# A change to a kernel

A Trainium2 kernel in raw Bass. Each change is traced through the code before it is run; then its result is given, and at the end why.

## The inputs

From the reference program:

~~~python
D_MODEL = 1024
BATCH = 1
SEQ = 512
DEPTH = 2
N_MIXERS = 4
D_FF = 2816
NORM_EPS = 1e-6
N_SUBLAYERS = 3
N_ADA = 3 * N_SUBLAYERS
POOL_WINDOWS = (2, 4, 8, 16)
POOL_GROUP = D_MODEL // len(POOL_WINDOWS)
POOL_MAX_W = max(POOL_WINDOWS)
FOX_HEADS = 16
FOX_HEAD_DIM = D_MODEL // FOX_HEADS
FOX_BLOCK = 128
S5_GROUP = 16
S5_GROUPS = D_MODEL // S5_GROUP
S5_STATE = 64
S5_DT_MIN = 1e-3
S5_DT_MAX = 1e-1
CONV_WIDTH = 3
LAYERS_PER_MIXER = tuple(len(range(m, DEPTH, N_MIXERS)) for m in range(N_MIXERS))
HEAD_DIM = 64
A_HEADS = 8
B_HEADS = 4
DILATED_CONFIGS = ((128, 1), (512, 4), (2048, 16))
MAX_WINDOW = 2048
Q_BLOCK = 128
A_WIDTH = A_HEADS * HEAD_DIM
B_QK_WIDTH = B_HEADS * 2 * HEAD_DIM
B_V_WIDTH = B_HEADS * 2 * HEAD_DIM
ATTN_IN = 3 * A_WIDTH + 2 * B_QK_WIDTH + B_V_WIDTH
ATTN_OUT = A_WIDTH + B_V_WIDTH
ATTN_SPLITS = (A_WIDTH, 2 * A_WIDTH, 3 * A_WIDTH, 3 * A_WIDTH + B_QK_WIDTH, 3 * A_WIDTH + 2 * B_QK_WIDTH)
LRU_WIDTH = D_MODEL
LRU_BLOCKS = 8
def setup_inputs(seed=0):
    out = dict(first_inputs(seed))
    for name, value in second_inputs(seed + 1).items():
        if name != "x":
            out[name + "_2"] = value
    return out
def setup_inputs(seed=0):
    import zlib
    import numpy as np
    out = dict(_drawn_inputs(seed))
    spreads = {}
    factors = {'norm_g': 3.893,
     'pool_scale': 3.228,
     'fox_q_gain': 8.0,
     'fox_k_gain': 8.0,
     'attn_norm_2': 3.626,
     'a_q_norm_2': 32.708,
     'a_k_norm_2': 40.372,
     'b_q_norm_2': 7.292,
     'b_k_norm_2': 7.352,
     'b_sub_norm_2': 157.857,
     'b_lam_q1_2': 32.448,
     'b_lam_k1_2': 200.0,
     'rec_norm_2': 20.439,
     'rec_conv_b_2': 13.783,
     'rec_gate_a_b_2': 58.646,
     'rec_gate_x_b_2': 57.278,
     'ffn_norm_2': 18.45,
     'ffn_conv_b_2': 31.924}
    for name, (base, spread) in spreads.items():
        noise = np.random.default_rng([zlib.crc32(name.encode()), seed]).standard_normal(out[name].shape)
        drawn = base * np.exp(spread * noise) if base else spread * noise
        out[name] = __import__('jax').numpy.asarray(drawn.astype(out[name].dtype))
    for name, factor in factors.items():
        out[name] = (out[name] * factor).astype(out[name].dtype)
    return out
~~~

## The kernel

This version passes the check below. Parts that the changes do not touch are left out, as marked.

~~~python
from contextlib import ExitStack, nullcontext
import numpy as np
import concourse.bass as bass
from concourse import mybir
F32, F32R, BF16, I32 = mybir.dt.float32, mybir.dt.float32r, mybir.dt.bfloat16, mybir.dt.int32
ALU = mybir.AluOpType
ACT = mybir.ActivationFunctionType
S, D, KT = 512, 1024, 8
DFF, FFN2 = 2816, 3072
NSUB = 6
ADA = 3 * D
EPS = 1e-6
# ... lines 13 to 19 left out
BLOCKS = [(kt, qt) for kt in range(4) for qt in range(kt, 4)]
# ... lines 21 to 29 left out
SUM_SLOT = 3
# ... lines 31 to 38 left out
_COLS = [("adab", NSUB * 24), ("ng", NSUB * KT), ("cond", KT), ("pscale", KT), ("attn_norm", KT), ("rec_norm", KT),
# ... lines 40 to 56 left out
def cols(h):
    return slice(0, S) if h is None else slice(HALF * h, HALF * h + HALF)
# ... lines 59 to 124 left out
    for st, after in zip(plan, plan[1:] + [None]):
# ... lines 126 to 129 left out
def build(nc, A, out, upto=None):
    plan, NCH = make_plan(upto)
    ctx = ExitStack()
    with ctx:
# ... lines 134 to 152 left out
        with ExitStack() as temps:
            WK = sb("WK", [128, 4, S], F32, temps)
            SG = sb("SG", [128, 2, S], F32, temps)
            PR = sb("PR", [128, 2, S], F32, temps)
# ... lines 157 to 159 left out
        TBa = sb("TBa", [128, 2, 1280])
        TBb = sb("TBb", [128, 1280])
        par = sb("par", [128, NCOL])
        ident = sb("ident", [128, 128])
# ... lines 164 to 170 left out
        st4 = sb("st4", [128, 6, 4])
# ... lines 172 to 175 left out
        Z = sb("Z", [128, 4, 4])
        rz = sb("rz", [128, 4, 4])
# ... lines 178 to 180 left out
        QB = arena[:, 0:4096].rearrange("p (k t) -> p k t", k=KT)
        KB = arena[:, 4096:8192].rearrange("p (k t) -> p k t", k=KT)
        VB = arena[:, 8192:12288].rearrange("p (k c) -> p k c", k=4)
        XIN = QB.rearrange("p k t -> p (k t)").rearrange("p (a c) -> p a c", a=4)
# ... lines 185 to 188 left out
        ada_tiles = [acc[:, 1, 1024:2048], acc[:, 1, 2048:3072], piece[:, 0:1024]]
        accf = acc[:, :, :].rearrange("p a c -> p (a c)")
        SP_ = accf[:, 0:5120].rearrange("p (s c) -> p s c", s=4)
        OT = accf[:, 5120:6144].rearrange("p (s q w) -> p s q w", s=2, q=4)
        OT_flat = lambda pair: OT[:, pair % 2, :, :].rearrange("p q w -> p (q w)")
        TB = [TBb[:, :], piece[:, 0:1280], TBa[:, 0, :], TBa[:, 1, :]]
        SQ_JUNK = piece[:, 1280:1536].bitcast(BF16).rearrange("p (q w) -> p q w", q=4)
        ZT = arena[:, 0:4096].rearrange("p (a c) -> p a c", a=4)
        acc_tiles = acc[:, :, :].rearrange("p a c -> p (a c)").rearrange("p (k t) -> p k t", k=12)
        spare_tiles = piece[:, :].rearrange("p (k t) -> p k t", k=3)
        def lru_r(t):
            o = (4096 if t < 4 else 10240) + 512 * (t % 4)
            return arena[:, o:o + 512]
        def lru_i(t):
            return acc_tiles[:, t, :]
        def lru_t(t):
            if t >= 6:
                return bands[:, 512 * (t % 2):512 * (t % 2) + 512]
            return (SG, PR, HT)[t // 2][:, t % 2, :]
        def lru_a(t):
            return arena[:, 512 * (t - 2):512 * (t - 2) + 512] if 2 <= t < 6 else spare_tiles[:, t % 2, :]
        XOUT = acc_tiles[:, 0:8, :].rearrange("p k t -> p (k t)").rearrange("p (a c) -> p a c", a=4)
        lru_x = spare_tiles[:, 2, :]
        def gelu_at(i):
            return acc_tiles[:, 8:12, :] if i == 0 else WK[:, :, :]
        PS = [ctx.enter_context(nc.psum_tensor(f"PS{i}", [128, 4, 512], F32)) for i in range(2)]
        def plain(fox, i):
            return fox or i >= COMBINED
        def tile_of(fox, i):
            return i if fox else SECOND[i]
        def before(pair, a, b):
            n = min(max(pair - PAIRS, 0), COMBINED)
            return a * (pair - n) + b * n
        def t_rounds(fox, i):
# ... lines 223 to 228 stand in the diff
        raw_full = [sem(f"raw_full{r}") for r in range(RING)]
        ada0_in = [sem(f"ada0_in{i}") for i in range(8)]
        ada_in = [sem(f"ada_in{i}") for i in range(ADA_RING)]
        bias_in = [sem(f"bias_in{i}") for i in range(4)]
        hi_done, lo_done, chunk_used, bank_free = (sem(n) for n in (
            "hi_done", "lo_done", "chunk_used", "bank_free"))
        ident_in, cond_in, mods_in, rest_in, bands_in = (sem(n) for n in (
            "ident_in", "cond_in", "mods_in", "rest_in", "bands_in"))
        x_in = [sem(f"x_in{i}") for i in range(2)]
        ones_done, identb_done, bonesr_done, first_squares, x_copied, root_kept = (sem(n) for n in (
            "ones_done", "identb_done", "bonesr_done", "first_squares", "x_copied", "root_kept"))
        x_copied_vec, x_copied_late = (sem(n) for n in ("x_copied_vec", "x_copied_late"))
        cond_act, cond_wide, cond_done, ada0_step, ada_step = (sem(n) for n in (
            "cond_act", "cond_wide", "cond_done", "ada0_step", "ada_step"))
        xt_done, x_ready, sq_ready, sq_added, sq_used, mean_ready = (sem(n) for n in (
            "xt_done", "x_ready", "sq_ready", "sq_added", "sq_used", "mean_ready"))
        tile_done = sem("tile_done")
        seed_ready, root_ready, rb_ready = (sem(n) for n in (
            "seed_ready", "root_ready", "rb_ready"))
        ht_done, hh_done, h_ready, vec_step, act_step = (sem(n) for n in (
            "ht_done", "hh_done", "h_ready", "vec_step", "act_step"))
        gate_act, act_hi, a_ready, conv_base, tap_done, prod = (sem(n) for n in (
            "gate_act", "act_hi", "a_ready", "conv_base", "tap_done", "prod"))
        qk_square, qk_stat, qk_var, qk_root, qk_done, v_half = (sem(n) for n in (
            "qk_square", "qk_stat", "qk_var", "qk_root", "qk_done", "v_half"))
        qk_hi, qk_lo, f_read, f_wide = (sem(n) for n in ("qk_hi", "qk_lo", "f_read", "f_wide"))
        f_neg, f_exp, f_log, cum_done, cum_out = (sem(n) for n in (
            "f_neg", "f_exp", "f_log", "cum_done", "cum_out"))
        score_done, s_ready, p_ready, tr_done, pt_act, pt_vec = (sem(n) for n in (
            "score_done", "s_ready", "p_ready", "tr_done", "pt_act", "pt_vec"))
        pv_done, pv_read, sub_normed, o_turned, o_hi, o_ready = (sem(n) for n in (
            "pv_done", "pv_read", "sub_normed", "o_turned", "o_hi", "o_ready"))
        bias_masked, rz_ready, combined, sub_summed, rz_spread, rz_copied = (sem(n) for n in (
            "bias_masked", "rz_ready", "combined", "sub_summed", "rz_spread", "rz_copied"))
# ... lines 263 to 281 left out
        def root_bank(ps, h):
            return ps[:, 2 + h, 0:HALF] if h is not None else ps[:, 2:4, 0:HALF]
        def P(name, i=0, n=1):
            c = COL[name] + i
            return par[:, c:c + n]
        def attn_scales(fox):
            return [0, 0, 1, 1] if fox else [2, 3, 4, 5]
        def qk_dst(fox, i):
            if fox:
                return (QB if i < 2 else KB)[:, 4 * (i % 2):4 * (i % 2) + 4, :]
            return (QB if i % 2 == 0 else KB)[:, 4 * (i // 2):4 * (i // 2) + 4, :]
        block = ctx.enter_context(nc.Block())
        @block.sync
        def _(sp):
            x_rows = A["x"].rearrange("b (a p) c -> p (b a) c", p=128)
            nmod = COL["cond"]
            sp.dma_start(P("cond", 0, KT), A["params"][:, nmod:nmod + KT]).then_inc(cond_in, 16)
            sp.dma_start(ident[:, :], A["ident"]).then_inc(ident_in, 16)
# ... lines 300 to 302 left out
            def load(c, slot):
                sp.dma_start(raw[:, slot, :], A["stream"][c, :, :]).then_inc(raw_full[slot], 16)
# ... lines 305 to 344 left out
        def _(pl):
# ... lines 346 to 356 left out
            for st in plan:
                if st["kind"] == "attend":
                    if st["fox"]:
                        pl.wait_ge(rest_in, 48)
                        pl.wait_ge(cum_done, 1)
                        for qt in range(4):
                            pl.dma_start(negcum[:, SEG[qt]:SEG[qt + 1]], HT[0:HEADS, 0, 0:128 * (qt + 1)]).then_inc(cum_out, 16)
                        pl.wait_ge(cum_out, 64)
                    for i in range(PAIRS):
# ... lines 366 to 370 left out
                        for u in range(2):
                            h, slot = 2 * tile_of(st["fox"], i) + u, 2 * (pair % 2) + u
                            if st["fox"]:
                                pl.dma_start(TB[slot], negcum[h:h + 1, :].broadcast_to((128, SEG[4]))).then_inc(bias_in[slot], 16)
                            else:
                                table = h if h < 8 else 8 + (h - 8) // 2
                                pl.dma_start(TB[slot], A["alibi"][table, :, :]).then_inc(bias_in[slot], 16)
                        for u in range(2) if st["fox"] else ():
                            slot = 2 * (pair % 2) + u
                            pl.wait_ge(bias_in[slot], 16 * (i // 2 + 1))
                            for qt in range(4):
                                diagonal = TB[slot][:, SEG[qt + 1] - 128:SEG[qt + 1]]
# ... lines 383 to 409 left out
        def _(act):
# ... lines 411 to 426 left out
            F(P("cond", 0, KT), P("cond", 0, KT), ACT.Silu).then_inc(cond_act, 1)
            act.wait_ge(ones_done, 1)
            F(st4[:, 5, :], ones[:, 0:4], ACT.Abs_reciprocal_sqrt)
            act.wait_ge(ident_in, 16)
            F(identb[:, :], ident[:, :], ACT.Copy).then_inc(identb_done, 1)
# ... lines 432 to 441 left out
            def first_square(a, i):
                F(WK[:, a, :] if i == 0 else (WK[:, 2, :], SH0)[a], XIN[:, a, 512 * i:512 * i + 512], ACT.Square,
                  accum_out=st4[:, 3 + i, a:a + 1]).then_inc(first_squares, 1)
            def square(nm, k, h=None):
# ... lines 446 to 452 left out
                slot = (i - 1) % 3 if i >= 1 and k else SUM_SLOT
                F(WK[:, slot, cols(h)], X[:, k, cols(h)], ACT.Square).then_inc(sq_ready, 1)
            def seed(nm, h):
                act.wait_ge(mean_ready, norm_at(nm, h))
                a = slice(2 * h, 2 * h + 2) if nm["n"] else slice(0, 4)
                F(st4[:, 1, a], st4[:, 0, a], ACT.Abs_reciprocal_sqrt).then_inc(seed_ready, 1)
# ... lines 459 to 498 left out
            def pair_exp(pair, i, rounds):
                n = 0
                for rnd, qts in enumerate(ROUNDS):
                    for u in range(2):
                        for qt in qts:
# ... lines 504 to 506 left out
                            slot = 2 * (pair % 2) + u
                            act.wait_ge(s_ready, 8 * pair + n)
                            if n == 1 and pair >= 2:
                                act.wait_ge(rz_ready, pair - 1)
                            seg = SP_[:, slot, SEG[qt]:SEG[qt + 1]]
                            F(seg, seg, ACT.Exp, bias=NM[:, slot, qt:qt + 1], scale=-1.0,
                              accum_out=Z[:, slot, qt:qt + 1]).then_inc(p_ready, 1)
            def turned_copies(pair, i, fox, g):
# ... lines 515 to 517 left out
                for r, (bank, mine) in enumerate(t_rounds(fox, i)):
                    n = min(4, 10 * (1 + plain(fox, i)) - m)
                    if mine:
                        act.wait_ge(tr_done, before(pair, 5, 3) + r + 1)
                        F(PTS[:, m:m + n, :], attend_bank(bank, g)[:, 0:128 * n], ACT.Copy).then_inc(pt_act, 1)
                    m += n
            def hidden_group(st, e, g, c_end, cv, j, dt, it):
# ... lines 525 to 543 left out
                F(dst, PR[:, :, :], ACT.Copy).then_inc(act_hi, 1)
            for st in plan:
# ... lines 546 to 625 left out
                elif kind == "attproj":
# ... lines 627 to 629 left out
                    for i in range(4):
# ... lines 631 to 651 left out
                        for p in range(2):
# ... lines 653 to 656 left out
                            F(PR[:, :, :], SG[:, :, :], ACT.Abs_reciprocal_sqrt).then_inc(qk_root, 1)
# ... lines 658 to 673 left out
                elif kind == "attend":
                    p0, fox = st["a"] // 2, st["fox"]
                    for i in range(2, PAIRS + 2):
                        if i < PAIRS:
                            pair_exp(p0 + i, i, (0,))
                        if plain(fox, i - 2):
# ... lines 680 to 682 left out
                            F(OT_flat(p0 + i - 2), attend_bank(7, g), ACT.Copy).then_inc(rz_copied, 1)
                        if i < PAIRS:
                            pair_exp(p0 + i, i, (1,))
                        if 4 <= i < 4 + COMBINED and not fox:
                            act.wait_ge(o_turned, i - 4 + 1)
                            F(HH[:, SECOND[i - 4], :], attend_bank(TURN_BANK, g), ACT.Copy, scale=gains[:, 6:7]).then_inc(o_hi, 1)
# ... lines 689 to 694 left out
                        if plain(fox, i - 2):
                            F(HH[:, tile_of(fox, i - 2), :], OT_flat(b), ACT.Copy).then_inc(o_hi, 1)
                        else:
# ... lines 698 to 701 left out
                            for qt in range(4):
                                F(SQ_JUNK[:, qt, :], OT[:, b % 2, qt, :], ACT.Square, accum_out=SZ[:, b % 2, qt:qt + 1])\
                                    .then_inc(sub_summed, 1)
                elif kind == "rec":
# ... lines 706 to 727 left out
                    def sigmoids(t0, half):
                        for t in (t0, t0 + 1):
                            ps, b = PS[(g0 + half) % 2], 2 * (t % 2)
                            F(lru_r(t), ps[:, b, :], ACT.Sigmoid, bias=P("gbias", 2 * t)).then_inc(gates_done, 1)
                            F(lru_i(t), ps[:, b + 1, :], ACT.Sigmoid, bias=P("gbias", 2 * t + 1)).then_inc(gates_done, 1)
# ... lines 733 to 812 left out
        def _(dve):
# ... lines 814 to 837 left out
            def log1p_half(w, e, z, p):
                link(TS(z, e, 2.0, None, ALU.add))
                link(nc.vector.reciprocal(z, z))
# ... lines 841 to 848 left out
            def late_constants():
                dve.wait_ge(rest_in, 48)
                link(TS(sp4[:, 0, :], P("aparam", 0, KT), -1.0, None, ALU.mult))
                link(TS(sp4[:, 6, :], sp4[:, 0, :], 0.0, None, ALU.max))
                TT(sp4[:, 0, :], sp4[:, 0, :], P("aparam", 0, KT), ALU.min).then_inc(sp_neg, 1)
                link(nc.vector.tensor_tensor_reduce(WK[:, 0, 0:64], P("lam", 0, 64), P("lam", 64, 64), 1.0, 0.0,
                                                    ALU.mult, ALU.add, lam[:, 0:1]))
                nc.vector.tensor_tensor_reduce(WK[:, 0, 64:128], P("lam", 128, 64), P("lam", 192, 64), 1.0, 0.0,
                                               ALU.mult, ALU.add, lam[:, 1:2]).then_inc(lam_dot, 1)
                for i, (nm, f) in enumerate([("fq", 0.125), ("fk", 1.0), ("aq", 0.125), ("ak", 1.0), ("bq", 0.125),
                                             ("bk", 1.0), ("bsub", 1.0 - 0.2)]):
                    TS(gains[:, i:i + 1], P(nm), f, None, ALU.mult)
# ... lines 861 to 883 left out
            def ada0_done(k):
                dve.wait_ge(ada0_step, 2 * k + 2)
                shift, scale = mod[:, 0, k:k + 1], mod[:, 0, 8 + k:9 + k]
                TT(shift, shift, P("adab", k), ALU.add)
                link(STT(scale, scale, scale0[:, k:k + 1], P("ng", k), ALU.add, ALU.mult))
            def first_square(a, i):
                junk = (SG if i == 0 else PR)[:, a % 2, :]
                src = XIN[:, a, 512 * i:512 * i + 512]
                nc.vector.tensor_tensor_reduce(junk, src, src, 1.0, 0.0, ALU.mult, ALU.add,
                                               st4[:, 3 + i, a:a + 1]).then_inc(first_squares, 1)
            def first_mean(nm):
                dve.wait_ge(first_squares, 8)
                link(TT(st4[:, 0, :], st4[:, 3, :], st4[:, 4, :], ALU.add))
                TS(st4[:, 0, :], st4[:, 0, :], 1.0 / D, EPS, ALU.mult, ALU.add).then_inc(mean_ready, 1)
# ... lines 898 to 924 left out
            def norm_mean(nm, h):
                dve.wait_ge(sq_used, norm_at(nm, h) - 1)
                a, ps = slice(2 * h, 2 * h + 2), PS[nm["g"] % 2]
                TS(st4[:, 0, a], ps[:, 2 + h, STAT + a.start:STAT + a.stop], 1.0 / D, EPS, ALU.mult, ALU.add)\
                    .then_inc(mean_ready, 1)
            def norm_root(nm, h):
                a = slice(2 * h, 2 * h + 2) if nm["n"] else slice(0, 4)
                v, y, t_ = st4[:, 0, a], st4[:, 1, a], st4[:, 2, a]
# ... lines 933 to 936 left out
            def h_scale(nm, j):
                (k, h), s = h_parts(nm)[j], nm["s"]
                gain = mod[:, s, 8 + k:9 + k] if s is not None else P(nm["gain"], nm["gcol"] + k)
# ... lines 940 to 1004 left out
            def modulation(s):
                lo = 16 if s == 0 else 0
                link(TT(mod[:, s, lo:24], mod[:, s, lo:24], P("adab", 24 * s + lo, 24 - lo), ALU.add))
                if s:
                    link(STT(mod[:, s, 8:16], mod[:, s, 8:16], 1.0, P("ng", KT * s, KT), ALU.add, ALU.mult))
# ... lines 1010 to 1012 left out
                if s == 1:
                    link(TT(gate, gate, P("pscale", 0, KT), ALU.mult))
# ... lines 1015 to 1024 left out
                    if by_chunk:
                        dve.wait_ge(chunk_used, c + n)
                    else:
                        dve.wait_ge(tile_done, st["td"] + n)
                    x, p = X[:, k, cols(h)], PS[g % 2][:, k - 4, cols(h)]
                    if gate is None:
                        ins = TT(x, p, x, ALU.add)
                    else:
                        ins = STT(x, p, gate[:, k:k + 1], x, ALU.mult, ALU.add)
                    ins.then_inc(bank_free if k == 7 and h != 0 else x_ready, 1)
                for t in range(st["full"]):
                    split_until(c + chunks_to(nt, t) + RING - 1)
                    add_x(4 + t)
                    for k in (1, 2, 3, 4) if t == 0 else (4 + t,):
                        add_square(nm, k)
                norm_head(nm, add_x)
            def pair_scores(pair, i, fox, g, rounds):
                if 0 in rounds and i >= 2:
                    dve.wait_ge(tr_done, before(pair - 1, 5, 3))
                for rnd, qts in enumerate(ROUNDS):
                    for u in range(2) if rnd in rounds else ():
                        slot = 2 * (pair % 2) + u
                        if rnd == 0 and fox:
                            dve.wait_ge(bias_masked, 2 * pair + u + 1)
                        elif rnd == 0:
                            dve.wait_ge(bias_in[slot], 16 * (4 + i // 2 + 1))
                        dve.wait_ge(score_done, 6 * pair + 2 * rnd + u + 1)
                        for qt in qts:
                            w, o = 128 * (qt + 1), (128 if qt == 2 else 0)
                            nc.vector.tensor_tensor_reduce(
                                SP_[:, slot, SEG[qt]:SEG[qt + 1]], attend_bank(u + 2 * (rnd == 1), g)[:, o:o + w],
                                TB[slot][:, SEG[qt]:SEG[qt + 1]], -1.0, 3e38,
                                ALU.add, ALU.min, NM[:, slot, qt:qt + 1]).then_inc(s_ready, 1)
            def pair_sums(pair, i, fox):
# ... lines 1059 to 1065 stand in the diff
                TT(rz[:, slot + 1, :], rz[:, slot + 1, :], Z[:, slot, :], ALU.mult).then_inc(rz_ready, 1)
                dve.wait_ge(rz_ready, pair + 1)
                for qt in (3, 2, 1, 0):
                    first, second = (SP_[:, slot + u, SEG[qt]:SEG[qt + 1]] for u in range(2))
                    STT(first, second, rz[:, slot + 1, qt:qt + 1], first, ALU.mult, ALU.add).then_inc(combined, 1)
            def turned_copies(pair, i, fox, g):
                if pair >= 1:
                    dve.wait_ge(pv_done, pair)
                m = 0
                for r, (bank, on_act) in enumerate(t_rounds(fox, i)):
                    n = min(4, 10 * (1 + plain(fox, i)) - m)
                    if not on_act:
                        dve.wait_ge(tr_done, before(pair, 5, 3) + r + 1)
                        nc.vector.tensor_copy(PTS[:, m:m + n, :], attend_bank(bank, g)[:, 0:128 * n]).then_inc(pt_vec, 1)
                    m += n
            def hidden_group(st, e, g, cv, j, dt, it):
                dve.wait_ge(a_ready, e + 1 + it * 2)
                if st["conv"] is None:
                    dve.wait_ge(gate_act, e + 1 + it * 2)
                    TT(PR[:, :, :], SG[:, :, :], PS[g % 2][:, 2:4, :], ALU.mult).then_inc(bank_free, 1)
                else:
                    for tap in (1, 0):
                        sh = 2 - tap
                        for t in range(4):
                            col = COL["ffnconv"] + ((st["conv"] * 12 + j) * 4 + t) * 4 + tap
                            w = par[:, col:col + 1] if isinstance(it, int) else par[:, bass.ds(it * 32 + col, 1)]
                            dve.wait_ge(conv_base if tap else tap_done, 4 * cv + t + 1 + it * 8)
                            y = WK[:, t, sh:S]
                            ins = STT(y, PS[g % 2][:, t, 0:S - sh], w, y, ALU.mult, ALU.add)
                            if tap:
                                ins.then_inc(tap_done, 1)
                            elif t == 3:
                                ins.then_inc(bank_free, 1)
                    dve.wait_ge(gate_act, e + 1 + it * 2)
                    TT(PR[:, :, :], SG[:, :, :], WK[:, 2:4, :], ALU.mult).then_inc(prod, 1)
# ... lines 1101 to 1103 left out
                TT(dst, PR[:, :, :], hi.bitcast(F32), ALU.subtract).then_inc(a_ready, 1)
            for st in plan:
                kind, c, g = st["kind"], st["c"], st["g"]
                if kind == "start":
# ... lines 1108 to 1118 left out
                    link(TS(scale0[:, :], P("adab", KT, KT), 1.0, None, ALU.add))
# ... lines 1120 to 1236 left out
                elif kind == "attproj":
                    for i in range(4):
                        c += 4
                        if st["fox"] and i == 0:
# ... lines 1241 to 1247 left out
                            m, p, mn = accf[0:HEADS, 5120:5632], SG[0:HEADS, 0, :], PR[0:HEADS, 0, :]
                            link(TS(mn, PS[(g + 1) % 2][0:HEADS, 0, :], P("bf")[0:HEADS, :], None, ALU.add))
# ... lines 1250 to 1258 left out
                            nc.vector.tensor_tensor_scan(HT[0:HEADS, 0, :], ones[0:HEADS, 0:1].broadcast_to((HEADS, S)), p,
# ... lines 1260 to 1267 left out
                        for p in range(2):
# ... lines 1269 to 1272 left out
                            y, t = PR[:, :, :], WK[:, 2 * p:2 * p + 2, :]
# ... lines 1274 to 1298 left out
                elif kind == "attend":
                    p0, fox = st["a"] // 2, st["fox"]
                    for i in range(2, PAIRS + 2):
# ... lines 1302 to 1311 left out
                        if plain(fox, i - 2):
                            o = OT_flat(b)
                            dve.wait_ge(rz_copied, before(b + 1, 1, 0))
                            TT(o, attend_bank(6, g), o, ALU.mult).then_inc(pv_read, 1)
                        else:
                            if i >= 4:
                                dve.wait_ge(o_turned, i - 3)
                            TT(OT[:, b % 2, :, :], attend_bank(6, g).rearrange("p (q w) -> p q w", q=4),
                               rz[:, 2 * (b % 2), :].unsqueeze(2).broadcast_to((128, 4, 128)), ALU.mult)\
# ... lines 1321 to 1323 left out
                        if 3 <= i and not plain(fox, i - 3):
# ... lines 1325 to 1327 left out
                            TT(ot, ot, RS[:, b % 2, :].unsqueeze(2).broadcast_to((128, 4, 128)), ALU.mult)\
                                .then_inc(sub_normed, 1)
                        if 4 <= i < 4 + COMBINED and not fox:
                            k = SECOND[i - 4]
                            dve.wait_ge(o_hi, p0 + FINISHED[fox][i - 4])
                            STT(HL[:, k, :], attend_bank(TURN_BANK, g), gains[:, 6:7], HH[:, k, :].bitcast(F32),
# ... lines 1334 to 1336 left out
                        if plain(fox, i - 2):
                            k = tile_of(fox, i - 2)
# ... lines 1339 to 1449 left out
        def _(pe):
            MM = nc.tensor.matmul
            def unit(c, half, g, operands, first, last, dc=0, swap=False, lo_after=None, signal=None, after_halves=False):
# ... lines 1453 to 1457 left out
                if lo_after:
                    for j in range(4):
                        MM(PS[g % 2][:, j, :], weights(wh, j), operands(j)[0], start=first, stop=False)
                        MM(PS[g % 2][:, j, :], weights(wl, j), operands(j)[0], start=False, stop=False)
                    pe.wait_ge(*lo_after)
                    for j in range(4):
                        mm = MM(PS[g % 2][:, j, :], weights(wh, j), operands(j)[1], start=False, stop=last)
                else:
                    for j in range(4):
                        xh, xl = operands(j)
                        if swap:
                            w = slice(512 * half, 512 * half + 512)
# ... lines 1470 to 1472 left out
                        for i, (l, x) in enumerate(trio):
                            mm = MM(PS[g % 2][:, j, :], l, x, start=(first and i == 0), stop=(last and i == 2),
                                    skip_group_check=after_halves)
# ... lines 1476 to 1497 left out
            def halved_units(c, g, nm, inserts, skip_after):
                ps, m = PS[g % 2], nm["m"]
                for h in range(2):
                    for k in range(m):
# ... lines 1502 to 1510 left out
                        if first:
                            pe.wait_ge(x_ready, nm["x"])
                            for j in range(4):
                                if j == 3:
                                    pe.wait_ge(bank_free, g - 1)
                                MM(ps[:, j, cols(h)], weights(wh, j), hh, start=True, stop=False, skip_group_check=True)
                                MM(ps[:, j, cols(h)], weights(wl, j), hh, start=False, stop=False, skip_group_check=True)
                        pe.wait_ge(h_ready, at_)
                        for j in range(4):
                            o = ps[:, j, cols(h)]
                            mm = MM(o, weights(wh, j), hl, start=False, stop=False, skip_group_check=True)
                            if not first:
                                MM(o, weights(wh, j), hh, start=False, stop=False, skip_group_check=True)
                                mm = MM(o, weights(wl, j), hh, start=False, stop=False, skip_group_check=True)
# ... lines 1525 to 1532 left out
            def keep_busy(g, n):
                for _ in range(n):
                    MM(PS[g % 2][:, 1, :], identb[:, :], identb[:, :].unsqueeze(1).broadcast_to((128, 4, 128)),
                       start=True, stop=True, skip_group_check=True)
            def square_sums(nm, h):
                ps = PS[nm["g"] % 2]
                pe.wait_ge(sq_added, nm["sa"] + x_parts(nm).index((7, h)))
                for a in (2 * h, 2 * h + 1):
                    mm = MM(ps[:, 2 + h, STAT + a:STAT + a + 1], WK[:, SUM_SLOT, 128 * a:128 * a + 128], ones[:, 0:1],
                            start=True, stop=True, skip_group_check=True)
                mm.then_inc(sq_used, 1)
            def first_pair(c, g, nm):
                def part(u, r, k, w, x, start, stop):
                    for j in range(4):
                        o = 512 * (k % 2) + 128 * j
                        mm = MM(PS[(g + u) % 2][:, j, :], w[:, r, o:o + 128], x[:, k, :], start=start, stop=stop)
                    return mm
                def high(u, k):
                    cc = c + 2 * (k // 2) + u
                    pe.wait_ge(hi_done, cc + 1)
                    part(u, cc % RING, k, wh, HH, k == 0, False)
                    pe.wait_ge(lo_done, cc + 1)
                    part(u, cc % RING, k, wl, HH, False, False)
                def low(u, k):
                    cc = c + 2 * (k // 2) + u
                    pe.wait_ge(h_ready, nm["h"] + k + 1)
                    mm = part(u, cc % RING, k, wh, HL, False, k == KT - 1)
                    if k % 2:
                        mm.then_inc(chunk_used, 1)
                for k in range(KT):
                    pe.wait_ge(hh_done, nm["h"] + k + 1)
                    high(0, k)
                    if k == KT - 1:
                        low(0, k)
                    if k == 0:
                        pe.wait_ge(x_copied_late, 4)
                    high(1, k)
                    if k < KT - 1:
                        low(0, k)
                    low(1, k)
            def spread_root(nm, h):
                ps, halves = PS[nm["g"] % 2], (h,) if nm["n"] else (0, 1)
# ... lines 1575 to 1582 stand in the diff
                    pe.wait_ge(out_rows, 1)
                else:
                    pe.wait_ge(bank_free, g - 1)
                for a in range(4):
                    for k in range(4):
                        mm = nc.tensor.transpose(PS[g % 2][:, a, 128 * k:128 * k + 128],
                                                 X[:, 4 * half + k, 128 * a:128 * a + 128], ident[:, :])
                mm.then_inc(xt_done, 1)
            def last_rows(st, c, g, nt):
                pe.wait_ge(bank_free, g - 1)
                for k in range(nt):
                    r, w = (c + k // 2) % RING, slice(512 * (k % 2), 512 * (k % 2) + 512)
                    if k % 2 == 0:
                        pe.wait_ge(lo_done, c + k // 2 + 1)
                    for a in range(4):
                        t = slice(128 * a, 128 * a + 128)
                        for i, (l, x) in enumerate(((AH[:, k, t], wh[:, r, w]), (AH[:, k, t], wl[:, r, w]),
                                                    (AL[:, k, t], wh[:, r, w]))):
                            mm = MM(PS[g % 2][:, a, :], l, x, start=(k == 0 and i == 0), stop=(k == nt - 1 and i == 2))
                        if k == nt - 1:
                            mm.then_inc(tile_done, 1)
                    if k % 2 and k < nt - 1:
                        mm.then_inc(chunk_used, 1)
                    if k == 4:
                        turn_back(g + 1, 0)
                    if k == 8:
                        turn_back(g + 1, 1)
            def tilewise(st, c, g, nt, operand, ready=None):
                nm, behind = st["next"], 0
                order, signals, _ = tail_signals(nt, st["full"])
                pe.wait_ge(bank_free, g - 1)
                for t, h in order:
                    if h == 1:
                        pe.wait_ge(x_ready, x_count(nm, x_parts(nm).index((4 + t, 0))))
                    for k in range(nt):
# ... lines 1618 to 1620 left out
                            pe.wait_ge(lo_done, c + b // 8 + 1)
                        if h == 1 and behind == 6:
                            pe.wait_ge(bank_free, nm["g"] - 1)
                            square_sums(nm, 0)
                        if h == 1 and behind == 11:
                            spread_root(nm, 0)
                        behind += h == 1
                        if ready and k == 0:
                            pe.wait_ge(*ready(t))
                        xh, xl = (x[:, cols(h)] for x in operand(t, k))
                        w = slice(128 * (b % 8), 128 * (b % 8) + 128)
                        for i, (l, x) in enumerate(((wh[:, r, w], xh), (wh[:, r, w], xl), (wl[:, r, w], xh))):
                            mm = MM(PS[g % 2][:, t, cols(h)], l, x, start=(k == 0 and i == 0),
                                    stop=(k == nt - 1 and i == 2), skip_group_check=True)
                        if b % 8 == 7 and h != 0:
                            mm.then_inc(chunk_used, 1)
                    if nm and not signals[t, h][0]:
                        mm.then_inc(tile_done, 1)
            def score_mms(pair, k, g, rounds):
                for rnd, qts in enumerate(ROUNDS):
                    for qt in qts if rnd in rounds else ():
                        w, o = 128 * (qt + 1), (128 if qt == 2 else 0)
                        for u in range(2):
                            rows = slice(64 * u, 64 * u + 64)
                            mm = MM(attend_bank(u + 2 * (rnd == 1), g)[:, o:o + w], QB[rows, k, 128 * qt:128 * qt + 128],
                                    KB[rows, k, 0:w], start=True, stop=True, skip_group_check=True)
                            if qt == qts[-1]:
                                mm.then_inc(score_done, 1)
            def value_mms(pair, i, fox, g):
                bank, slot, col = attend_bank(6, g), 2 * (pair % 2), 128 * tile_of(fox, i)
                pe.wait_ge(pt_act, before(pair + 1, 2, 2))
                if plain(fox, i):
                    pe.wait_ge(rz_ready, pair + 1)
# ... lines 1654 to 1663 stand in the diff
                    for kt in range(4):
                        for u in range(2):
                            at_, n = 10 * u + KT_AT[kt], 4 - kt
                            mm = MM(bank[64 * u:64 * u + 64, 128 * kt:512], VB[:, kt, col + 64 * u:col + 64 * u + 64],
                               PTS[:, at_:at_ + n, :].rearrange("p n q -> p (n q)"), start=(kt == 0), stop=(kt == 3),
                               skip_group_check=True)
                else:
                    for qt in range(4):
                        for kt in range(qt + 1):
                            mm = MM(bank[:, 128 * qt:128 * qt + 128], PTS[:, KT_AT[kt] + qt - kt, :], VB[:, kt, col:col + 128],
                                    start=(kt == 0), stop=(kt == qt), skip_group_check=True)
                mm.then_inc(pv_done, 1)
            def transposes(pair, i, fox, g):
                if plain(fox, i):
                    pe.wait_ge(p_ready, 8 * pair + 8)
                    blocks = [(u, kt, qt) for u in range(2) for kt, qt in BLOCKS]
                else:
                    pe.wait_ge(combined, 4 * (i + 1))
                    blocks = [(0, kt, qt) for kt, qt in BLOCKS]
                for r, (bank, _) in enumerate(t_rounds(fox, i)):
                    if bank == 6 and r < 3 and pair >= 1:
                        pe.wait_ge(pv_read, pair)
                    if r == 4 and fox:
                        pe.wait_ge(pt_act, before(pair, 2, 2) + 1)
                    if r == 3 and not fox:
                        pe.wait_ge(pt_act, before(pair, 2, 2) + 1)
                    if r == 4 and not fox:
                        pe.wait_ge(pt_vec, before(pair, 3, 1) + 1)
                    for m, (u, kt, qt) in enumerate(blocks[4 * r:4 * r + 4]):
                        mm = nc.tensor.transpose(attend_bank(bank, g)[:, 128 * m:128 * m + 128],
                                                 SP_[:, 2 * (pair % 2) + u, SEG[qt] + 128 * kt:SEG[qt] + 128 * kt + 128],
                                                 ident[:, :])
                    mm.then_inc(tr_done, 1)
            def turn_pair(pair, i, fox, g):
                pe.wait_ge(sub_normed, i + 1)
                if i:
                    pe.wait_ge(o_ready, KT - 1 + FINISHED[fox][i - 1])
                for qt in range(4):
                    mm = nc.tensor.transpose(attend_bank(TURN_BANK, g)[:, 128 * qt:128 * qt + 128],
                                             OT[:, pair % 2, qt, :], ident[:, :])
                mm.then_inc(o_turned, 1)
            def h_tile(k, j):
                return HH[:, k, :], HL[:, k, :]
            def a_tile(k, j):
                return AH[:, k, :], AL[:, k, :]
            for st in plan:
                kind, c, g, n = st["kind"], st["c"], st["g"], st["n"]
                h_ready_at = lambda k: [(h_ready, st["h"] - KT + k + 1)]
                nm = plan[plan.index(st) - 1] if kind in ("ffn", "attproj", "rec", "poolmix") else None
                if kind == "start":
                    pe.wait_ge(ident_in, 16)
# ... lines 1715 to 1722 stand in the diff
                            pe.wait_ge(x_in[k // 4], 16)
                        if k == 6:
                            pe.wait_ge(cond_done, 1)
                        for a in range(4):
                            mm = nc.tensor.transpose(PS[k // 4][:, k % 4, 128 * a:128 * a + 128],
                                                     XIN[:, a, 128 * k:128 * k + 128], ident[:, :])
                        mm.then_inc(xt_done, 1)
                elif kind == "norm":
                    if st["m"] == 0:
                        pe.wait_ge(x_copied, 3)
                        pe.wait_ge(x_copied_vec, 1)
                        spread_root(st, 0)
                        pe.wait_ge(identb_done, 1)
                        keep_busy(0, 5)
                elif kind == "ffn":
                    e = st["e"]
                    c_last = c + sum(4 * ng + nt for ng, nt in st["halves"])
                    for ng, nt in st["halves"]:
                        pairs, e2 = ng // 2, e
                        if nm:
                            if st is plan[2]:
                                first_pair(c, g, nm)
                            else:
                                group(c, g, KT, h_tile, h_ready_at, nm=nm)
                                group(c + 4, g + 1, KT, h_tile)
                            c, g, e2, pairs, nm = c + 8, g + 2, e2 + 2, pairs - 1, None
                        with pe.Fori(0, pairs) as it:
                            for u in range(2):
                                group(c + 4 * u, g + u, KT, h_tile, dc=it * 8, dg=it * 2)
                        c, g, e2 = c + 8 * pairs, g + 2 * pairs, e2 + 2 * pairs
                        if ng % 2:
                            group(c, g, KT, h_tile)
                            c, g, e2 = c + 4, g + 1, e2 + 1
                        for half in range(2):
# ... lines 1757 to 1764 left out
                elif kind == "poolmix":
                    for h in range(2):
                        for part in range(2):
# ... lines 1768 to 1772 left out
                            r, ps = (c + part) % RING, PS[(g + part) % 2]
                            for kk in range(4):
                                k, w = 4 * part + kk, slice(256 * kk, 256 * kk + 256)
                                pe.wait_ge(h_ready, nm["h"] + KT * h + k + 1)
                                for a in (2 * h, 2 * h + 1):
                                    o, t = ps[:, a, 256 * (kk // 2):256 * (kk // 2) + 256], slice(128 * a, 128 * a + 128)
                                    for i, (l, x) in enumerate(((HH[:, k, t], wh[:, r, w]), (HH[:, k, t], wl[:, r, w]),
                                                                (HL[:, k, t], wh[:, r, w]))):
                                        mm = MM(o, l, x, start=(kk == 0 and i == 0), stop=(kk == 3 and i == 2),
                                                skip_group_check=True)
# ... lines 1783 to 1790 left out
                    def pool(d, h=None):
                        half, j, o = d // 4, d % 4, d // 2 * 2 * BAND
                        for b in {None: (0, 1, 2, 3), 0: (0, 1), 1: (1, 2, 3)}[h]:
# ... lines 1794 to 1796 left out
                            mm = MM(PS[(g + 2 + half) % 2][:, j, 128 * b + lo:128 * b + hi], ZT[:, b, 128 * d:128 * d + 128],
                                    bands[:, w + lo:w + hi], start=(b == (1 if h else 0)),
                                    stop=(b == (1 if h == 0 else 3)), skip_group_check=True)
# ... lines 1800 to 1813 left out
                elif kind == "attproj":
                    q = st["q"]
                    def stat(gq, ts, idx):
                        def go():
                            pe.wait_ge(bonesr_done, 1)
                            for t in ts:
                                pe.wait_ge(qk_lo, idx + t + 1)
                                MM(PS[gq % 2][:, t, :], bonesr[:, :], SH[:, t, :], start=True, stop=False)
                                MM(PS[gq % 2][:, t, :], bonesr[:, :], SL[:, t, :], start=False, stop=True).then_inc(qk_stat, 1)
                        return go
                    def forget(c=c, g=g):
# ... lines 1825 to 1828 left out
                        for k in range(KT):
                            MM(bank[0:48, :], wh[:, r, 128 * k:128 * k + 48], HH[:, k, :], start=(k == 0), stop=False,
                               skip_group_check=True)
                            mm = MM(bank[0:HEADS, :], wh[:, r, 128 * k:128 * k + HEADS], HL[:, k, :], start=False,
                                    stop=(k == KT - 1), skip_group_check=True)
                        mm.then_inc(chunk_used, 1)
                    inserts = None
                    for i in range(6):
# ... lines 1837 to 1844 left out
                        else:
                            if i == 5:
                                def scores(pair, i, rounds, s_read, g=g, fox=st["fox"], q=st["q"]):
                                    def go():
# ... lines 1849 to 1853 left out
                                        score_mms(pair, tile_of(fox, i), g + 1, rounds)
# ... lines 1855 to 1866 left out
                elif kind == "attend":
                    p0, fox = st["a"] // 2, st["fox"]
                    for i in range(2, PAIRS + 2):
# ... lines 1870 to 1872 left out
                        if i < PAIRS:
                            pe.wait_ge(s_ready, 8 * (p0 + i))
                            score_mms(p0 + i, tile_of(fox, i), g, (0, 1))
# ... lines 1876 to 1878 left out
                        if i < PAIRS:
                            pe.wait_ge(s_ready, 8 * (p0 + i) + 4)
                            score_mms(p0 + i, tile_of(fox, i), g, (2,))
# ... lines 1882 to 1916 left out
def _pack(inp):
# ... lines 1918 to 1988 left out
    put("cond", cols(f["c"]))
# ... lines 1990 to 2011 left out
    put("lam", np.broadcast_to(lam, (128, 256)))
    at, to = np.arange(128)[:, None], np.arange(BAND)[None]
# ... lines 2014 to 2020 left out
def _tables():
    ident = np.eye(128, dtype=np.float32)
# ... lines 2023 to 2029 left out
    for h in range(12):
        c = count if h < 8 else causal * 1
        b = np.where(c > 0, np.log(np.maximum(c, 1)) - slopes[h].astype(np.float64) * dist, MASKED)
        for qt in range(4):
            alibi[h, :, SEG[qt]:SEG[qt + 1]] = b[128 * qt:128 * qt + 128, 0:128 * (qt + 1)]
    return ident, mask, bones, alibi
def kernel(**inputs):
# ... lines 2037 to 2039 left out
    ident, mask, bones, alibi = _tables()
    arrays = {"x": np.ascontiguousarray(inputs["x"]), "ada_w": np.ascontiguousarray(inputs["ada_w"]),
              "stream": stream, "params": params, "ident": ident, "mask": mask, "bones": bones, "alibi": alibi}
# ... lines 2043 to 2049 left out
~~~

## The check

Each version is built for the chip and then run in the instruction-level simulator with its race detector on. The run must end, and the outputs must be finite and agree with the reference within bounds. A version can fail by a data race, a semaphore race, a deadlock, NaN or inf, wrong values, a read of memory that it has not written, or a refusal by the build. The simulator fills memory that was never written with NaN and refuses most reads of bytes that still belong to an earlier tile. The race detector takes semaphore waits and drains, with what follows from them, as order. Queue order serves between TensorE's matmuls and transposes, except in the row-tile case below; on another engine it does not order a compute instruction's write after an earlier compute instruction's read, whatever the distance. It also counts as data races, when nothing orders them, two engines on one PSUM bank and 32-partition quadrant, reads included; two matmuls from different row tiles of one tiling mode into one bank and quadrant; and two Pool instructions in which different Q7 cores both read or both write the same 16 partitions, the cores being counted from each operand's start partition. A wait on an engine's compute instruction covers its earlier compute instructions. Most reads of SBUF or PSUM bytes last written under another tensor's name are refused, padding included.

## Change 1, to the kernel above

~~~diff
--- before.py
+++ after.py
@@ -223,6 +223,8 @@
             if i == 0:
                 return T_AHEAD[fox]
             return T_FIRST if fox else T_PLAIN if plain(fox, i) else T_COMBINED
+        def rz_wide(pair):
+            return PR[:, pair % 2, :]
         def attend_bank(b, g):
             return PS[(g + b // 4) % 2][:, b % 4, :]
         negcum = nc.dram_tensor("negcum", (HEADS, SEG[4]), F32, kind="Internal").ap()
@@ -1059,7 +1061,9 @@
                 slot = 2 * (pair % 2)
                 dve.wait_ge(p_ready, 8 * pair + 8)
                 if plain(fox, i):
-                    nc.vector.reciprocal(rz[:, slot:slot + 2, :], Z[:, slot:slot + 2, :]).then_inc(rz_ready, 1)
+                    nc.vector.reciprocal(rz_wide(pair).rearrange("p (q u f) -> p u q f", q=4, u=2),
+                                         Z[:, slot:slot + 2, :].unsqueeze(3).broadcast_to((128, 2, 4, 64)))\
+                        .then_inc(rz_ready, 1)
                     return
                 link(nc.vector.reciprocal(rz[:, slot:slot + 2, :], Z[:, slot:slot + 2, :]))
                 link(TS(rz[:, slot + 1, :], rz[:, slot + 1, :], lam[:, 5:6], None, ALU.mult))
@@ -1575,8 +1579,8 @@
                 pe.wait_ge(root_ready, norm_at(nm, h))
                 for a in (a for half in halves for a in (2 * half, 2 * half + 1)):
                     o = 128 * (a % 2)
-                    mm = MM(ps[:, 2 + a // 2, o:o + 128], st4[:, 1, a:a + 1].broadcast_to((128, 128)), ident[:, :],
-                            start=True, stop=True, skip_group_check=True)
+                    mm = nc.tensor.transpose(ps[:, 2 + a // 2, o:o + 128], st4[:, 1, a:a + 1].broadcast_to((128, 128)),
+                                             ident[:, :])
                 mm.then_inc(rb_ready, 1)
             def turn_back(g, half):
                 if half:
@@ -1654,10 +1658,8 @@
                     if not fox:
                         pe.wait_ge(pt_vec, before(pair, 3, 1) + 2)
                     for qt in range(4):
-                        for u in range(2):
-                            mm = MM(attend_bank(7, g)[64 * u:64 * u + 64, 128 * qt:128 * qt + 128],
-                                    rz[:, slot + u, qt:qt + 1].broadcast_to((128, 64)), ident[:, :],
-                                    start=True, stop=True, skip_group_check=True)
+                        t = slice(128 * qt, 128 * qt + 128)
+                        mm = nc.tensor.transpose(attend_bank(7, g)[:, t], rz_wide(pair)[:, t], ident[:, :])
                     mm.then_inc(rz_spread, 1)
                 pe.wait_ge(pt_vec, before(pair + 1, 3, 1))
                 if plain(fox, i):
@@ -1715,8 +1717,8 @@
                     pe.wait_ge(cond_act, 1)
                     for i in range(KT):
                         o = 128 * (i % 4)
-                        mm = MM(PS[1][:, 2 + i // 4, o:o + 128], P("cond", i).broadcast_to((128, 128)), ident[:, :],
-                                start=True, stop=True, skip_group_check=True)
+                        mm = nc.tensor.transpose(PS[1][:, 2 + i // 4, o:o + 128], P("cond", i).broadcast_to((128, 128)),
+                                                 ident[:, :])
                     mm.then_inc(cond_wide, 1)
                     for k in range(KT):
                         if k % 4 == 0:
~~~

### Trace

1. The diff, hunk by hunk.
 - Hunk 1 adds `rz_wide(pair)`, which is `PR[:, pair % 2, :]`: 512 fp32 per partition, inside `PR`.
 - Hunk 2 (`pair_sums`, plain pairs) sends the reciprocal of Z to `rz_wide(pair)`, viewed as (u q f) = (2, 4, 64), instead of to `rz`. It still increments `rz_ready` by 1.
 - Hunk 3 (`spread_root`) replaces a matmul against `ident` with a transpose. The PSUM slices and `rb_ready` are unchanged.
 - Hunk 4 (`value_mms`) replaces eight 64-column matmuls with four 128-column transposes of `rz_wide(pair)` into `attend_bank(7, g)`. `rz_spread` is kept.
 - Hunk 5 (start) makes the same replacement for `cond` into `PS[1]` banks 2 and 3. `cond_wide` is kept.

2. Index check of hunks 2 and 4. The destination column is 128q + 64u + f. The iteration order is u, q, f, and the source is `Z[:, slot:slot + 2, :].unsqueeze(3)` broadcast to (128, 2, 4, 64). For u=1, q=2, f=5 the value 1/Z[p, slot+1, 2] goes to column 325. The transpose for qt=2 takes columns 256 to 383, so column 325 becomes output row 69, inside 64..127, the u=1 half. Output column p of that tile receives query p. The old matmul put `rz[:, slot + u, qt]` on rows 64u to 64u+63, so the values agree.

3. Operand legality. The VectorE reciprocal reads Z and writes PR, both fp32 in SBUF, with three free dims and partitions from dim 0. A transpose is a matmul with data and identity in fp32, and its output is fp32 in PSUM. Four outputs of 128 columns fill one 2 KiB bank exactly. The output now starts at partition 0 and covers 128 partitions, so the two column tiles become one. TensorE writes to bank 7 stay in queue order.

4. Does the transpose in hunk 3 disturb partial sums in the same bank? It writes bank 2 + a//2, columns 0 to 255, and `square_sums` uses `start=True, stop=True` there with `STAT` columns. No sum stays open in those statistics; only written bits could be cleared, and the Trainium skill's PSUM page says the clearing touches bits, not data. The statistics are read before `root_ready`, for which `pe.wait_ge(root_ready, norm_at(nm, h))` waits. Values are the same broadcast of `st4[:, 1, a:a + 1]`.

5. Hunk 5: eight tiles, i = 0..3 in bank 2 and i = 4..7 in bank 3, each at o = 128*(i % 4). `pe.wait_ge(cond_act, 1)` and the earlier `ident_in` wait precede them. Both waits survive, so this hunk closes.

6. Semaphores. `rz_ready` still rises once per pair: pair 0 to 1, pair 1 to 2, the last plain pair likewise. PE waits `pair + 1` before the transposes. `rz_spread` still has one increment per plain pair, now on the last of four instructions. No wait is removed, and there is no new cycle.

7. Who owns the bytes of PR during attention? The allocations read `with ExitStack() as temps:` then `WK = sb("WK", [128, 4, S], F32, temps)`, SG and PR through the same `temps`. That stack closes before `TBa = sb("TBa", [128, 2, 1280])`. On closing, the bytes are free, and what is allocated next takes them. Sizes per partition: WK 8192, SG 4096, PR 4096, so from the base PR spans 12288 to 16383. TBa is 10240 and TBb 5120, together 15360. Lines 157 to 159 are not shown.

8. Can the unseen lines move TBa and TBb clear of PR? If nothing precedes TBa, then TBb spans 10240 to 15359 and overlaps PR; but then `par` would start at 15360 and overlap PR's tail too, and `par` is live all through. That count does not fit the passing kernel, so something permanent most likely precedes TBa. PTS holds 20 blocks of 128 for a plain pair, at fp32 10240 bytes, and its allocation is not printed. With it first, TBa spans 10240 to 20479 and PR falls at TBa offsets 2048 to 6143: `TBa[:, 0, :]` from its column 512, and the first 256 columns of `TBa[:, 1, :]`. The exact neighbour remains an inference, but scoping PR in `temps` means later attention storage is meant to reuse it.

9. The printed code is consistent with that. `TB = [TBb[:, :], piece[:, 0:1280], TBa[:, 0, :], TBa[:, 1, :]]` gives pair 0 the slots outside TBa and puts odd pairs in TBa. None of the printed attend branches touched WK, SG or PR; `SQ_JUNK` sits in `piece` and `OT` in `accf`.

10. Running the loop under that layout. Fox pair 0: DVE waits `p_ready` 8 and writes PR[:, 0, :], which lies in TB[2]. Pair 1 uses slots 2 and 3; Pool runs `pl.dma_start(TB[slot], ...)` for u = 0, 1, then masks the diagonals, and DVE reads TB[2] after `bias_masked` 3. Pair 3 loads TB[2] again. Pair 2 writes PR[:, 0, :] again, after `p_ready` 24.

11. Is there a line that orders the DVE write of PR against those DMA writes? The Pool waits in lines 366 to 370 are left out. A load needs the slot's previous reader, `s_ready`; the printed waits on `rz_ready` are in ACT (`act.wait_ge(rz_ready, pair - 1)`), DVE itself and PE. DVE's `p_ready` wait covers ACT's exponentials of the same pair, not the DMA for the next use of the slot. The PE transposes read PR later still. The write and the DMA therefore have no printed ordering line. An ordered schedule would still let one name's bytes be read under the other.

12. Reuse of PR within its own ring: pair 2 rewrites the half that pair 0's transposes read. Printed DVE lines make that plausible, as `turned_copies` waits `pv_done` at `pair`, and `pv_done` follows the transposes on PE. This place closes for the middle pairs, provided `pair_sums` of pair+2 follows it in the left-out loop lines.

13. Weighing. The layout arithmetic, spread and semaphore counts hold. The riskiest access is the DVE write of `rz_wide` into PR, a tensor from a closed allocation scope, beside DMA and Pool writes of the bias tables. The likely first report is two unordered accesses to those bytes; a refused read of another tensor's bytes comes second. The unseen allocation lines leave room for a pass.

Verdict before the run: it fails with a data race (chance of passing: 25 in 100).

### Result

The version failed with a data race.

~~~text
RaceCondition: Single-core race (core 0)
WRITE(PR) without proper synchronization with prior op WRITE(TBa) that updates bias_in2 to 16, but this WRITE only waited on bias_in2 >= 0. The prior op is SDMA packets on SWDGE queue 0 (qPoolDynamic) engines 0,1,2,3,4,5,6,7,8,9,10,11,12,13,14,15 (#134 on engine 0).
Prior Instruction I-432 :  PL DMACopy wait:S[qk_done]>=8 out=[dt.float32@TBa_set:[[2560, 128], [1, 1280]]] in=[dt.float32@negcum_set+2560:[[0, 128], [1, 1280]]] queue=qPoolDynamic mode=Copy oob_is_err=True cce_op=AluOpType.bypass single_packet=False ant_dge_precooked=False  update:S[bias_in2]+=16
Current Instruction I-6002 : DVE Reciprocal wait:S[p_ready]>=8 out=[dt.float32@PR_set:[[1024, 128], [64, 2], [128, 4], [1, 64]]] in=[dt.float32@Z_set:[[16, 128], [1, 8], [0, 64]]]  update:S[rz_ready]++1
~~~

## Trying a fix

Steps 8, 10 and 11 found it: I-6002, pair 0's reciprocal into PR, has no wait covering I-432, the TBa load that takes bias_in2 to 16. The repair must leave those bytes: the small rz, read broadcast by the transposes, needs no other wide storage.

~~~diff
--- before.py
+++ after.py
@@ -224,6 +224,4 @@
                 return T_AHEAD[fox]
             return T_FIRST if fox else T_PLAIN if plain(fox, i) else T_COMBINED
-        def rz_wide(pair):
-            return PR[:, pair % 2, :]
         def attend_bank(b, g):
             return PS[(g + b // 4) % 2][:, b % 4, :]
@@ -1062,7 +1060,5 @@
                 dve.wait_ge(p_ready, 8 * pair + 8)
                 if plain(fox, i):
-                    nc.vector.reciprocal(rz_wide(pair).rearrange("p (q u f) -> p u q f", q=4, u=2),
-                                         Z[:, slot:slot + 2, :].unsqueeze(3).broadcast_to((128, 2, 4, 64)))\
-                        .then_inc(rz_ready, 1)
+                    nc.vector.reciprocal(rz[:, slot:slot + 2, :], Z[:, slot:slot + 2, :]).then_inc(rz_ready, 1)
                     return
                 link(nc.vector.reciprocal(rz[:, slot:slot + 2, :], Z[:, slot:slot + 2, :]))
@@ -1659,6 +1655,7 @@
                         pe.wait_ge(pt_vec, before(pair, 3, 1) + 2)
                     for qt in range(4):
-                        t = slice(128 * qt, 128 * qt + 128)
-                        mm = nc.tensor.transpose(attend_bank(7, g)[:, t], rz_wide(pair)[:, t], ident[:, :])
+                        for u in range(2):
+                            mm = nc.tensor.transpose(attend_bank(7, g)[64 * u:64 * u + 64, 128 * qt:128 * qt + 128],
+                                                     rz[:, slot + u, qt:qt + 1].broadcast_to((128, 64)), ident[:, :])
                     mm.then_inc(rz_spread, 1)
                 pe.wait_ge(pt_vec, before(pair + 1, 3, 1))
~~~

No attention instruction touches PR any more, and rz keeps the owner, slots and rz_ready count of the passing kernel. The eight transposes cover the same PSUM rows and columns as the old matmuls, and rz_spread still rises once per pair. The new risk is a transpose of a 64-column broadcast into partitions 64 to 127, which the build might refuse; a fault in the other transposes could also have been hidden. Both look small beside the removed race. Chance of passing: 80 in 100.

The patched version was refused by the build.

~~~text
DOES NOT COMPILE: (Matmult: I-14320)Source Kernel "kernel:"File "kernel.py",line 1658 [INTERNAL_ERROR] [NCC_IBIR151] PSUM partition on transpose matrix multiplication outputs must be 0, got partition 64 instead!
[cut]
~~~

### A second try, on top of the first

The first patch fell short: its own transposes are refused, so the run does not show whether the race is gone. NCC_IBIR151 at line 1658 wants a transpose's PSUM output at partition 0 and got 64 at I-14320. In value_mms the start is 64 * u, so u = 0 starts at 0 and u = 1 at 64. The original matmuls wrote the same rows and carry no such limit. A repair has to keep the transposes at partition 0 and fill rows 64 to 127 otherwise. One 128-column transpose of rz[:, slot] writes all rows, as in spread_root; the old matmul of rz[:, slot + 1] then overwrites the upper half, TensorE order holding between them. The other changed transposes, in spread_root and at the start, already begin at partition 0.

~~~diff
--- before.py
+++ after.py
@@ -1655,7 +1655,9 @@
                         pe.wait_ge(pt_vec, before(pair, 3, 1) + 2)
                     for qt in range(4):
-                        for u in range(2):
-                            mm = nc.tensor.transpose(attend_bank(7, g)[64 * u:64 * u + 64, 128 * qt:128 * qt + 128],
-                                                     rz[:, slot + u, qt:qt + 1].broadcast_to((128, 64)), ident[:, :])
+                        t = slice(128 * qt, 128 * qt + 128)
+                        nc.tensor.transpose(attend_bank(7, g)[:, t], rz[:, slot, qt:qt + 1].broadcast_to((128, 128)),
+                                            ident[:, :])
+                        mm = MM(attend_bank(7, g)[64:128, t], rz[:, slot + 1, qt:qt + 1].broadcast_to((128, 64)),
+                                ident[:, :], start=True, stop=True, skip_group_check=True)
                     mm.then_inc(rz_spread, 1)
                 pe.wait_ge(pt_vec, before(pair + 1, 3, 1))
~~~

Every transpose now starts at partition 0 in the form spread_root uses, and the matmul at partition 64 is one the passing kernel had. Its start=True replaces the transpose's upper rows, since both use all 128 contraction rows and follow queue order. The last matmul carries rz_spread, so the count per pair stays one. The remaining risk is a fault that the race hid, such as the written bits in a bank with both kinds of write; that looks small. Chance of passing: 86 in 100.

The patched version passed the check.

The run passed, so the build accepts the patch and the race detector reports no race; it was not run on a chip. The fault is cured: the reciprocals are back in `rz`. The first try's sentence that no attention instruction touches `PR` holds only for the printed attend lines: `attproj` still uses `PR`, and parts of the attend branches are left out. The patch gives up the four wide transposes: the spread of a plain pair again takes eight TensorE instructions, four of them matmuls, and the transposes' upper rows are overwritten. The transposes in `spread_root` and at the start passed along with the rest, with no run testing either alone.

## Why change 1 failed

The deciding rule is the check's: between a Pool DMA and a VectorE instruction, only semaphore waits and drains, with what follows from them, count as order. Before the change plain pairs wrote to `rz`, and no printed attend line touches `PR`. The first patch's refusal falls under the build's rule on where a transpose's output starts. A chip's results could be wrong too, since the Trainium skill's architecture page calls unsynchronised concurrent access to the same memory a real hazard. Reciprocals can destroy pair 1's bias table, or the load can destroy the reciprocals before PE reads them (not run).

The trace in hindsight. The trace's forecast was right, and its cause is the real one. Step 7 decided it by noticing that `PR` lives in `temps`; step 10 named the very pair of accesses, and step 11 the missing order.

Step 8's placement of PTS before `TBa` rested on left-out allocation lines. The result confirms the overlap, though not the offset of 2048. Step 11 rested partly on left-out Pool waits, a doubt the message closes. Step 12 leaned on left-out loop lines, and the results do not settle it: the patched version no longer uses `PR` there.

To carry over. When a change parks new data in a buffer from a scope that closes before later allocations, list the later tensors that may share its bytes, and find what orders each new access against each access to them, DMA loads and prefetches for the next pair included. An order is enough only where neither tensor's data is still needed when the other is written.
